# A change to a kernel

A Trainium2 kernel in raw Bass. Each change is traced through the code before it is run; then its result is given, and at the end why.

## The inputs

From the reference program:

~~~python
D_MODEL = 1024
BATCH = 1
SEQ = 256
DEPTH = 2
DEC_BATCH = 8
DEC_SEQ = 4
PAST_LEN = 1024
PAGE_SIZE = 128
N_HEADS = 16
HEAD_DIM = D_MODEL // N_HEADS
KV_HEADS = 4
HEADS_PER_KV = N_HEADS // KV_HEADS
KV_WIDTH = KV_HEADS * HEAD_DIM
ROT_DIM = HEAD_DIM // 4
ROPE_THETA = 500000.0
CMP_BLOCK = 32
SEL_BLOCK = 64
CMP_PER_SEL = SEL_BLOCK // CMP_BLOCK
TOP_N = 8
WINDOW = 512
Q_BLOCK = 64
N_BRANCH = 3
FORCE_BONUS = float(HEADS_PER_KV + 1)
NSA_IN_WIDTH = N_HEADS * HEAD_DIM + 6 * KV_WIDTH + N_BRANCH * N_HEADS
CONV_WIDTH = 3
CONV_DIM = D_MODEL
D_FF = (7 * D_MODEL) // 2
N_EXPERTS = 8
TOP_K = 2
N_ATTN_LAYERS = (DEPTH + 1) // 2
N_CONV_LAYERS = DEPTH // 2
N_DENSE_FFN = (DEPTH + 1) // 2
N_MOE_FFN = DEPTH // 2
EPS = 1e-6
kernel_name = 'nsa_shortconv_moe_hybrid_step'
~~~

The reference program's inputs, by name, type and shape:

~~~text
x_prompt: float32 [1, 256, 1024]
x_sample: float32 [8, 4, 1024]
cache_cmp_kv: float32 [1, 80, 128, 2, 4, 64]
cache_sel_kv: float32 [1, 80, 128, 2, 4, 64]
cache_win_kv: float32 [1, 8, 512, 2, 4, 64]
state_conv: float32 [1, 8, 2, 1024]
page_table: int32 [8, 8]
c_prompt: float32 [1, 1024]
c_sample: float32 [8, 1024]
w_ada: float32 [2, 1024, 6144]
b_ada: float32 [2, 6144]
g_norm_mix: float32 [2, 1024]
g_norm_ffn: float32 [2, 1024]
g_norm_final: float32 [1024]
w_nsa_in: float32 [1, 1024, 2608]
w_nsa_out: float32 [1, 1024, 1024]
w_cmp_k: float32 [1, 32, 64, 64]
pe_cmp_k: float32 [1, 32, 64]
w_cmp_v: float32 [1, 32, 64, 64]
pe_cmp_v: float32 [1, 32, 64]
w_conv_in: float32 [1, 1024, 3072]
w_conv: float32 [1, 3, 1024]
w_conv_out: float32 [1, 1024, 1024]
w_ff_gu: float32 [1, 1024, 7168]
w_ff_down: float32 [1, 3584, 1024]
w_router: float32 [1, 1024, 8]
b_router: float32 [1, 8]
w_moe_gu: float32 [1, 8, 1024, 7168]
w_moe_down: float32 [1, 8, 3584, 1024]
~~~

## The kernel

This version passes the check below. Parts that the changes do not touch are left out, as marked.

~~~python
from contextlib import ExitStack
import concourse.bass as bass
from concourse import mybir
F32 = mybir.dt.float32
F32R = mybir.dt.float32r
I32 = mybir.dt.int32
ALU = mybir.AluOpType
ACT = mybir.ActivationFunctionType
AX = mybir.AxisListType.X
D = 1024
DC = D // 128
SEQ = 256
NB, NT = 8, 4
NTOK = SEQ + NB * NT
HD = 64
FF = 3584
NE = 8
KVW = 256
PROJ = 2560
TAIL = 544
SCALE = HD ** -0.5
BIG = 1.0e30
EPS = 1e-6
RING = 6
SLOT = 2048
SLOTS_E = 128
TILES_E = 42
SPLIT = 3
HALF = SLOT // 2
SPLIT_F = 2
# ... lines 31 to 36 stand in the diff
SPLIT_AT_C = SPLIT_AT_F + TILES_F
TILES_C = 16
SPLIT_AT_M = SPLIT_AT_C + TILES_C
TOK = [(0, 128), (128, 128), (256, 32)]
CONSTS = [("ident", 128), ("causal", 256), ("rot", 128), ("ckcos", 32), ("cksin", 32), ("tcos", 24), ("tsin", 24),
          ("cmpadd", 16), ("cmpmul", 16), ("headsum", 128), ("bonus", 17), ("winmask", 4), ("newmask", 128),
          ("rowtok", 512), ("rowhead", 16), ("before", 289), ("repn", 128), ("vbdmask", 16), ("earlier", 128),
          ("ones", 128), ("iota", 128), ("valid", 3), ("eps", 1)]
AT = {}
_o = 0
for _n, _w in CONSTS:
    AT[_n] = (_o, _w)
    _o += _w
NCONST = _o
class Count:
    def __init__(self, sem):
        self.sem, self.n = sem, 0
    def inc(self, ins):
        ins.then_inc(self.sem, 1)
# ... lines 56 to 58 left out
def trunk(nc, A, O):
    with ExitStack() as ctx:
        def sb(name, shape, dt=F32):
            return ctx.enter_context(nc.sbuf_tensor(name, shape, dt))
        def sem(name):
            return ctx.enter_context(nc.semaphore(name))
        ps = ctx.enter_context(nc.psum_tensor("ps", [128, 8, 512], F32))
# ... lines 66 to 229 left out
        score = smp[:, 68:136].rearrange("p (t j) -> p t j", t=4)
# ... lines 231 to 257 left out
        s_mod_ready = sem("s_mod_ready")
# ... lines 259 to 293 left out
        s_probs_turned = sem("s_probs_turned")
        s_probsT_ready = sem("s_probsT_ready")
        s_pv_done = sem("s_pv_done")
        s_o_taken = sem("s_o_taken")
        s_bank_turned = sem("s_bank_turned")
        s_bank_act = sem("s_bank_act")
        s_bank_dve = sem("s_bank_dve")
        s_cmp_done = sem("s_cmp_done")
        s_sraw_ready = sem("s_sraw_ready")
        s_craw_ready = sem("s_craw_ready")
        s_srot_done = sem("s_srot_done")
        s_pcmp_done = sem("s_pcmp_done")
        s_crow_ready = sem("s_crow_ready")
        s_crow_turned = sem("s_crow_turned")
        s_key0_turned = sem("s_key0_turned")
        s_key0_taken = sem("s_key0_taken")
        s_rot_done = sem("s_rot_done")
        s_ck_ready = sem("s_ck_ready")
        s_seq_scores = sem("s_seq_scores")
# ... lines 313 to 318 stand in the diff
        s_group_pv = sem("s_group_pv")
        s_group_o = sem("s_group_o")
        s_wo_done = sem("s_wo_done")
        s_h_split = sem("s_h_split")
        s_ffn_silu = sem("s_ffn_silu")
        s_ffn_taken = sem("s_ffn_taken")
        s_ffn_act = sem("s_ffn_act")
        s_conv_copied = sem("s_conv_copied")
        s_state_taken = sem("s_state_taken")
        s_u_ready = sem("s_u_ready")
        s_tail_ready = sem("s_tail_ready")
        s_z_ready = sem("s_z_ready")
        s_state_in = sem("s_state_in")
        s_state_turned = sem("s_state_turned")
        s_tail_turned = sem("s_tail_turned")
        s_tail_rows = sem("s_tail_rows")
        s_kv_stored = sem("s_kv_stored")
        s_lgT_done = sem("s_lgT_done")
        s_lgT_taken = sem("s_lgT_taken")
# ... lines 338 to 377 left out
        s_modrow = sem("s_modrow")
# ... lines 379 to 388 left out
        def ada_tile():
            i = len(ada_at)
            ada_at.append(len(stream))
            w = A["w_ada"][i // 24][256 * (i % 4):256 * (i % 4) + 256, 1024 * (i // 4 % 6):1024 * (i // 4 % 6) + 1024]
            stream.append([(0, 128, w.rearrange("(k p) n -> p k n", p=128), 2)])
        for what in FIRST:
            if what == "a":
                ada_tile()
            else:
                c = len(cmp_at)
                cmp_at.append(len(stream))
                stream.append(("page", "cmp", c % 8, c // 8))
        T_GATES = len(stream)
        stream.append([(0, 128, quarter(A["w_nsa_in"][0], 0, 2560, 8, 48), 8)])
        nsa_at = []
        for i in range(2 * TILES_N):
            if i % 2 == 0:
                nsa_at.append(len(stream))
                stream.append([(0, 128, quarter(A["w_nsa_in"][0], 512 * (i // 2 % 2), 512 * (i // 4), 4, 512), 4)])
            if i in ADA_IN_N:
                ada_tile()
# ... lines 410 to 415 stand in the diff
            stream.append(("win", tau, kv))
        T_WO = len(stream)
        for ch in range(2):
            for gp in range(2):
                w = A["w_nsa_out"][0].rearrange("(g r d) n -> g d r n", g=4, r=4)
# ... lines 421 to 427 stand in the diff
            if i < 28:
                w, r0, c0 = A["w_ff_gu"][0], 512 * (i % 2), FF * (i // 2 % 2) + 512 * (i // 4)
            else:
                w, r0, c0 = A["w_ff_down"][0], 512 * ((i - 28) % 7), 512 * ((i - 28) // 7)
            stream.append([(0, 128, quarter(w, r0, c0, 4, 512), 4)])
        T_CI = len(stream)
        for jt in range(2):
            for wh in range(3):
                pair(A["w_conv_in"][0], wh * 1024 + jt * 512)
        T_CO = len(stream)
        for h in range(2):
            for ch in range(2):
                stream.append([(0, 128, quarter(A["w_conv_out"][0], 512 * h, ch * 512, 4, 512), 4)])
        T_MOE = len(stream)
        def by_pool(ent):
            return isinstance(ent, tuple) and ent[:2] == ("page", "sel") and ent[2] % 2 == 1 and ent[3] == 1
        total = [0] * RING
        need = []
        for n, ent in enumerate(stream):
# ... lines 447 to 454 left out
        for n in range(T_MOE):
            if n in ada_at:
                freed.append((s_ada_done, ada_at.index(n) + 1))
# ... lines 458 to 461 left out
                n_read += 1
                freed.append((s_pe_read, n_read))
        def wait_tile(pe, n):
            if need[n] is None:
                pe.wait_ge(s_values_in[stream[n][2] // 2], 128)
            else:
                pe.wait_ge(s_slot[n % RING], need[n])
        def wait_expert_tile(eng, e, i):
            q = (T_MOE + i) % RING
            eng.wait_ge(s_slot[q], e * (16 * TILES_E // RING) + (total[q] + 16 * (i // RING + 1)))
        def slot(n, kc=4):
            w = {2: 1024, 4: 512, 8: 48}[kc]
            return ring[:, n % RING, 0:kc * w].rearrange("p (k n) -> p k n", k=kc)
        def dst_n(ap):
            n = 1
            for d_ in ap.shape[1:]:
                n *= d_
            return n
        def turned(j, dst):
# ... lines 481 to 493 stand in the diff
        def j_keys(tau):
            return J_SEL + 16 * (tau - 1)
        def j_probs(tau):
            return J_SEL + 12 * min(tau + 1, 3) + 4 * tau
        def pages(n):
            return ring[:, n % RING, :].rearrange("p (k n) -> p k n", k=8)
        block = ctx.enter_context(nc.Block())
        @block.sync
        def _(sp):
            sp.dma_start(pgt[:], A["page_table"].rearrange("(o b) p -> o (b p)", o=1)).then_inc(s_pages_in, 16)
            page = {}
            for n, ent in enumerate(stream):
                if n == cmp_at[0]:
                    sp.wait_ge(s_pages_in, 16)
                if isinstance(ent, tuple) and ent[0] == "page":
                    _, kind, b, kv = ent
                    src = A["cache_cmp_kv"] if kind == "cmp" else A["cache_sel_kv"]
                    if kind == "cmp" or kv == 0:
                        page[b] = [sp.value_load(pgt[0:1, b * 8 + j:b * 8 + j + 1], min_val=0, max_val=src.shape[1] - 1)
# ... lines 513 to 517 left out
                if isinstance(ent, tuple) and ent[0] == "page":
                    for j in range(8):
                        sp.dma_start(pages(n)[:, j, :], src[0, bass.ds(page[b][j], 1), :, kv].rearrange("o r g d -> (o r) (g d)")
                                     ).then_inc(s_slot[n % RING], 16)
                    continue
                if isinstance(ent, tuple):
                    _, tau, kv = ent
                    for b2 in range(2):
                        sp.dma_start(pages(n)[:, 4 * b2:4 * b2 + 4, :],
                                     A["cache_win_kv"][0, 2 * tau + b2, :, kv].rearrange("(j p) g d -> p j (g d)", p=128)
# ... lines 528 to 554 left out
        def _(g):
            g.wait_ge(s_wbd_clear, 1)
            for kv, nm_ in enumerate(("w_cmp_k", "w_cmp_v")):
                for g2 in range(2):
                    g.dma_start(wbd[64 * g2:64 * g2 + 64, kv, :, 64 * g2:64 * g2 + 64],
# ... lines 560 to 604 left out
        def _(a):
# ... lines 606 to 613 left out
            for kv, nm_ in enumerate(("pe_cmp_k", "pe_cmp_v")):
                for g2 in range(2):
                    a.dma_start(rowsP[:, kv * 128 + g2 * 64:kv * 128 + g2 * 64 + 64], A[nm_][0]).then_inc(s_rows_in, 16)
# ... lines 617 to 622 left out
            def mod_rows(s):
                a.wait_ge(s_ada_done, 4 * (s + 1))
                if s:
                    a.wait_ge(s_mod_turned, s)
                a.activation(modrow[:].rearrange("p (h n) -> p h n", h=2), mod_out(s), ACT.Copy).then_inc(s_modrow, 1)
# ... lines 628 to 649 left out
            def scale_shift(n):
                lay, v = n // 2, 3 * (n % 2)
                a.wait_ge(s_mod_ready, 6 * lay + v + 2)
# ... lines 653 to 663 left out
            for c in range(16):
# ... lines 665 to 670 left out
                if c in (4, 9):
                    mod_rows(c // 5)
# ... lines 673 to 692 left out
            for t, (_, m) in enumerate(TOK):
# ... lines 694 to 696 left out
            for ct in range(4):
                for i in range(4 * ct + 2, 4 * ct + 6):
                    proj_hi(i)
                    if i in (8, 12, 16):
                        mod_rows(i // 4)
# ... lines 702 to 730 left out
            a.activation(ScP, ScP, ACT.Exp, scale=SCALE).then_inc(s_cscore_exp, 1)
            for g in range(3):
                take_key0(g)
            a.wait_ge(s_sc_shift, 1)
            a.activation(PcG, PcG, ACT.Exp, scale=SCALE).then_inc(s_sc_exp, 1)
            for g in range(3, 12):
                take_key0(g)
            for i in range(34):
                if i < 32:
                    w = 128 * (2 - i // 16)
                    a.wait_ge(s_negmax_ready, i + 1)
                    for k in range(2):
                        a.activation(Ssb[:, i % 3, k * w:k * w + w], Ssb[:, i % 3, k * w:k * w + w], ACT.Exp,
                                     bias=small[:, 8 * (i % 3) + 2 + k:8 * (i % 3) + 3 + k], scale=SCALE,
                                     accum_out=small[:, 8 * (i % 3) + 4 + k:8 * (i % 3) + 5 + k]).then_inc(s_exp_ready, 1)
                if i >= 2:
                    u = i - 2
                    w = 128 * (2 - u // 16)
                    a.wait_ge(s_probs_turned, u + 1)
# ... lines 750 to 755 stand in the diff
                a.wait_ge(s_snegmax, tau + 1)
                for k, (lo, hi) in enumerate(((0, 1056), (1056, 1600))):
                    a.activation(SS[:, lo:hi], SS[:, lo:hi], ACT.Exp, bias=small[:, 38 + k:39 + k], scale=SCALE,
                                 accum_out=small[:, 40 + k:41 + k]).then_inc(s_sexp_ready, 1)
            exps(0)
            take_keys(1)
            for tau in range(4):
                if tau:
                    a.wait_ge(s_group_pv, tau)
                take(j_probs(tau), PT[:, 0:4, :])
                take(j_probs(tau) + 2, PT[:, 8:12, :])
                if tau < 3:
                    exps(tau + 1)
                if tau < 2:
                    take_keys(tau + 2)
            a.wait_ge(s_group_pv, 4)
            squares(1, range(3))
            ffn_hi(0)
            ffn_hi(1)
            squares(1, range(3, DC))
            deviation(1)
# ... lines 777 to 784 stand in the diff
                    j = i // 4
                    a.wait_ge(s_tile_done, 2 * (SPLIT_AT_F + 4 * j + 2))
                    if j >= 2:
                        a.wait_ge(s_ffn_act, j - 1)
                    else:
                        a.wait_ge(s_h_split, 8)
                    a.activation(sgF[:, j % 2], ps[:, 0:4, 0:NTOK], ACT.Silu).then_inc(s_ffn_silu, 1)
            conv_hi(0)
            squares(2, range(4, DC))
            a.dma_start(strow, A["state_conv"][0].rearrange("b j d -> (b j) d")).then_inc(s_state_in, 16)
            deviation(2)
            conv_hi(1)
            scale_shift(2)
            for i in range(2, TILES_C):
                conv_hi(i)
                k = (i - 3) // 2
                if i % 2 == 1 and k in (0, 1, 3, 4):
                    wh, jt = k % 3, k // 3
                    a.wait_ge(s_tile_done, 2 * (SPLIT_AT_C + 2 * k + 2))
                    b0 = 4 * (k % 2)
# ... lines 805 to 876 left out
        def _(v):
            ch = Count(s_dve_chain)
            def link(ins):
                ch.inc(ins)
                ch.wait(v)
# ... lines 882 to 897 left out
            def fold(s):
                lay, k = s // 6, s % 6
                v.wait_ge(s_mod_turned, s + 1)
                m = modT[:, lay, k]
                ins = v.tensor_tensor(m.rearrange("p (j h) s -> p j h s", h=2),
                                      mod_in(s).rearrange("p h (j r) -> p j h r", j=4)[:, :, :, 0:9],
                                      b_adaT[:, lay, 8 * k:8 * k + 8].rearrange("p (j h) -> p j h", h=2).unsqueeze(3
                                                                              ).to_broadcast([128, 4, 2, 9]), ALU.add)
                if k in (1, 4):
                    link(ins)
                    g_ = (g_mixT, g_ffnT)[k // 4]
                    ins = v.scalar_tensor_tensor(out=m, in0=m, scalar=1.0, in1=g_[:, lay].unsqueeze(2).to_broadcast([128, 8, 9]),
                                                 op0=ALU.add, op1=ALU.mult)
                ins.then_inc(s_mod_ready, 1)
# ... lines 912 to 918 left out
            def sample_scale_shift(n):
                lay, k = n // 2, 3 * (n % 2)
                v.wait_ge(s_mod_ready, 6 * lay + k + 2)
# ... lines 922 to 926 left out
                for t in range(NT):
                    ins = v.tensor_tensor(hS[:, :, :, t], nS[:, :, :, t], modT[:, lay, k, :, 1:9], ALU.add)
# ... lines 929 to 933 left out
            def norm_split(n, xh, xl, half=None):
                lay, k = n // 2, 3 * (n % 2)
                v.wait_ge(s_mod_ready, 6 * lay + k + 2)
# ... lines 937 to 939 left out
                for c in range(DC + 1):
                    if c < DC:
# ... lines 942 to 946 left out
                        ins = v.tensor_tensor(hS, nS, modT[:, lay, k, c, 1:9].unsqueeze(2).to_broadcast([128, NB, NT]), ALU.add)
# ... lines 948 to 959 left out
            def residual(lay, k, src, cs=range(DC)):
                v.wait_ge(s_mod_ready, 6 * lay + k + 1)
                for c in cs:
                    y = src(c)
                    ys = small[:, 64 + 32 * (c % 2):96 + 32 * (c % 2)]
                    v.scalar_tensor_tensor(out=xT[:, c, 0:SEQ], in0=y[:, 0:SEQ], scalar=modT[:, lay, k, c, 0:1],
                                           in1=xT[:, c, 0:SEQ], op0=ALU.mult, op1=ALU.add)
# ... lines 967 to 969 left out
                    v.tensor_tensor(xT[:, c, SEQ:], xT[:, c, SEQ:], ys, ALU.add).then_inc(s_x_ready, 1)
            def raw_keys(hh):
                kv, half = hh // 2, hh % 2
                raw = (kraw, vraw)[kv]
                v.wait_ge(s_cmp_done, hh + 1)
                if half == 0:
                    link(v.tensor_copy(peb[:, kv:kv + 1], ps[:, 6, 256:257]))
                v.tensor_scalar(raw[:, half], ps[:, 6, 0:256], peb[:, kv:kv + 1], None, ALU.add).then_inc(s_sraw_ready, 1)
            def rope_cmp(dst, raw, rot, g, n, o):
# ... lines 979 to 983 left out
                return v.tensor_tensor(f(dst), f(dst), f(ckt[:, o:o + g * n]), ALU.add)
            normalize(0)
            for c in range(16):
# ... lines 987 to 998 left out
                if c in (6, 11):
                    fold(c // 7)
# ... lines 1001 to 1037 left out
            def rope(grp, upto, ts=range(3)):
                v.wait_ge(s_proj_act, upto)
                v.wait_ge(s_proj_dve, upto)
                for t in ts:
# ... lines 1042 to 1063 left out
                    for x1, x2, tv, co, si in parts:
                        v.tensor_tensor(x1, tv[0], tv[1], ALU.subtract)
                        ins = v.tensor_tensor(x2, tv[2], tv[3], ALU.add)
                    ins.then_inc(s_rope_done, 1)
                    v.wait_ge(s_rope_done, 3 * grp + t + 1)
            for i in range(2, 20):
                proj_lo(i)
                if i in (10, 14, 17):
                    fold(2 + (i - 10) // 3)
# ... lines 1073 to 1079 left out
            for t, (_, m) in enumerate(TOK):
# ... lines 1081 to 1083 left out
            for t, (_, m) in enumerate(TOK):
# ... lines 1085 to 1089 left out
            for i in range(12):
                if i == 8:
                    v.wait_ge(s_crow_turned, 1)
                    v.tensor_scalar(praw[:, 0], ps[:, 7, 0:16], peb[:, 0:1], None, ALU.add)
                    v.tensor_scalar(praw[:, 1], ps[:, 7, 16:32], peb[:, 1:2], None, ALU.add).then_inc(s_craw_ready, 1)
# ... lines 1095 to 1131 left out
            for t in range(2):
                sc = ScP[:, t, :].rearrange("p (c g n) -> p c g n", c=8, g=2)
                for g2 in range(2):
                    ins = v.tensor_tensor(sc[:, :, g2, :],
                                          ps[:, CSBANK[g2], 256 + 64 * t:320 + 64 * t].rearrange("p (c n) -> p c n", c=8),
                                          ca[:, t].unsqueeze(1).to_broadcast([128, 8, 8]), ALU.add)
            link(ins)
            link(v.tensor_reduce(mxc, s32, AX, ALU.max))
# ... lines 1140 to 1144 left out
            for t in range(4):
                ins = v.tensor_reduce(grow[:, t, :], gtmp[:, t].rearrange("p h b -> p b h"), AX, ALU.add)
            link(ins)
            link(v.tensor_reduce(mx4, PcG, AX, ALU.max))
# ... lines 1149 to 1154 left out
            link(v.tensor_reduce(smc, s32, AX, ALU.add))
            link(v.tensor_scalar_max(smc, smc, 1e-30))
            link(v.reciprocal(smc, smc))
            for t in range(2):
                gv = vP[:, t, 512:560].rearrange("p (g k r b) -> p g k r b", g=2, k=2, r=4)
                for gp in range(2):
                    for k in range(2):
                        mv = smc[:, 16 * t:16 * t + 16].rearrange("p (g r k) -> p g r k", g=2, k=2)[:, gp, :, k]
                        ins = v.tensor_tensor(mv, mv, gv[:, gp, k, :, 0], ALU.mult)
            link(ins)
            v.tensor_tensor(s32, s32, smc.unsqueeze(2).to_broadcast([128, 32, 8]), ALU.mult).then_inc(s_cprob_ready, 1)
            v.wait_ge(s_cprob_turned, 1)
            v.tensor_copy(PTc[:], ps[:, 5, 0:256].rearrange("p (t n) -> p t n", t=2)).then_inc(s_cprobT_ready, 1)
            rf = [rank[:, i].rearrange("p t j i -> p (t j) i") for i in range(2)]
            sn = selneg.rearrange("p t j -> p (t j)")
            def select(i):
                if i == 0:
                    v.wait_ge(s_sc_exp, 1)
                    link(v.tensor_reduce(sm4, PcG, AX, ALU.add))
                    link(v.reciprocal(sm4, sm4))
                    v.tensor_tensor(PcG, PcG, sm4.unsqueeze(2).to_broadcast([128, 4, 32]), ALU.mult).then_inc(s_cprobs, 1)
# ... lines 1176 to 1182 stand in the diff
                    si_ = score[:, t].unsqueeze(1).to_broadcast([128, 17, 17])
                    sj_ = score[:, t].unsqueeze(2).to_broadcast([128, 17, 17])
                    v.tensor_tensor(rank[:, 0, t], si_, sj_, ALU.is_gt)
                    link(v.tensor_tensor(rank[:, 1, t], si_, sj_, ALU.is_equal))
                    link(v.tensor_tensor(rank[:, 1, t], rank[:, 1, t], C("before").rearrange("p (j i) -> p j i", j=17), ALU.mult))
                if i == 9:
                    link(v.tensor_tensor(rf[0], rf[0], rf[1], ALU.add))
                if i == 10:
                    link(v.tensor_reduce(sn, rf[0], AX, ALU.add))
                if i == 11:
                    v.tensor_scalar(sn, sn, 7.5, -BIG, ALU.is_gt, ALU.mult)
                    link(v.tensor_tensor(PcG, PcG, grow[:, :, 0].unsqueeze(2).to_broadcast([128, 4, 32]), ALU.mult))
            for i in range(35):
                if i < 32:
                    t = 1 - i // 16
                    w = 128 * (t + 1)
                    Sv = Ssb[:, i % 3, 0:2 * w].rearrange("p (k n) -> p k n", k=2)
                    mx, nm = small[:, 8 * (i % 3):8 * (i % 3) + 2], small[:, 8 * (i % 3) + 2:8 * (i % 3) + 4]
                    v.wait_ge(s_scores_done, i + 1)
                    if i >= 3:
                        v.wait_ge(s_probs_turned, i - 2)
                    v.tensor_tensor(Sv, ps[:, i % 3, 0:2 * w].rearrange("p (k n) -> p k n", k=2),
                                    C("causal")[:, 256 - w:256].unsqueeze(1).to_broadcast([128, 2, w]), ALU.add
                                    ).then_inc(s_scores_taken, 1)
                    v.wait_ge(s_scores_taken, i + 1)
                    link(v.tensor_reduce(mx, Sv, AX, ALU.max))
                    v.tensor_scalar_mul(nm, mx, -SCALE).then_inc(s_negmax_ready, 1)
                if 1 <= i < 33:
                    u = i - 1
                    t, hh = 1 - u // 16, u % 16
                    gp, r, g2 = hh // 8, (hh // 2) % 4, hh % 2
                    w = 128 * (t + 1)
                    Sv = Ssb[:, u % 3, 0:2 * w].rearrange("p (k n) -> p k n", k=2)
                    sm, rg = small[:, 8 * (u % 3) + 4:8 * (u % 3) + 6], small[:, 8 * (u % 3) + 6:8 * (u % 3) + 8]
                    v.wait_ge(s_exp_ready, 2 * (u + 1))
                    link(v.reciprocal(rg, sm))
                    h = gp * 8 + g2 * 4 + r
                    link(v.tensor_tensor(rg, rg, vP[:, t, 512 + 3 * h + 1:512 + 3 * h + 3], ALU.mult))
                    v.tensor_tensor(Sv, Sv, rg.unsqueeze(2).to_broadcast([128, 2, w]), ALU.mult).then_inc(s_probs_ready, 1)
                if i >= 3 and (i - 3) % 2 == 1:
                    u = i - 3
                    t, c = 1 - u // 16, (u % 16) // 2
# ... lines 1225 to 1230 stand in the diff
                v.wait_ge(s_group_scores, tau + 1)
                v.tensor_tensor(SS[:, 0:1024].rearrange("p (j n) -> p j n", j=16),
                                ps[:, 0:2, :].rearrange("p a (j n) -> p (a j) n", n=64),
                                selneg[:, tau, 0:16].unsqueeze(2).to_broadcast([128, 16, 64]), ALU.add)
                v.scalar_tensor_tensor(out=SS[:, 1024:1056], in0=ps[:, 3, 0:32], scalar=selneg[:, tau, 16:17], in1=nm_,
                                       op0=ALU.add, op1=ALU.add)
                v.tensor_copy(SS[:, 1060:1568], ps[:, 2, 4:512])
                v.tensor_tensor(SS[:, 1056:1060], ps[:, 2, 0:4], C("winmask"), ALU.add)
                link(v.tensor_tensor(SS[:, 1568:1600], ps[:, 3, 32:64], nm_, ALU.add))
                v.tensor_reduce(small[:, 36:37], SS[:, 0:1056], AX, ALU.max)
                link(v.tensor_reduce(small[:, 37:38], SS[:, 1056:1600], AX, ALU.max))
                v.tensor_scalar_mul(small[:, 38:40], small[:, 36:38], -SCALE).then_inc(s_snegmax, 1)
            shift(0)
            take_keys(1)
            for tau in range(4):
                SS = SS2[tau % 2]
                v.wait_ge(s_sexp_ready, 2 * (tau + 1))
                link(v.reciprocal(small[:, 42:44], small[:, 40:42]))
                link(v.tensor_tensor(small[:, 42:44], small[:, 42:44], grow[:, tau, 1:3], ALU.mult))
# ... lines 1250 to 1266 left out
                            c0 = 128 + b2 * 64 + gp * 32 + g2 * 16
                            t0 = SEQ + (2 * tau + b2) * NT
                            ins = v.tensor_copy(oT[p_, 4 * gp:4 * gp + 4, t0:t0 + NT],
                                                ps[p_, 7, c0:c0 + 16].rearrange("p (r t) -> p r t", t=NT))
                ins.then_inc(s_group_o, 1)
            def from_wo(c):
                v.wait_ge(s_wo_done, c + 1)
                return ps[:, c % 6, :]
            v.wait_ge(s_group_o, 4)
            def ffn_lo(i):
                v.wait_ge(s_split_hi, 2 * (SPLIT_AT_F + i + 1))
                v.tensor_tensor(flo[:, i % SPLIT_F, :], ring[:, ffn_at[i] % RING, :], fhi[:, i % SPLIT_F, :].bitcast(F32),
                                ALU.subtract).then_inc(s_lo_ready, 2)
            def from_dn(c):
                v.wait_ge(s_tile_done, 2 * (SPLIT_AT_F + 28 + 7 * (c // 4 + 1)))
                return ps[:, c, :]
            residual(0, 2, from_wo, range(3))
            ffn_lo(0)
            ffn_lo(1)
            residual(0, 2, from_wo, range(3, DC))
# ... lines 1287 to 1294 stand in the diff
                    j = (i - 5) // 4
                    sg = sgF[:, j % 2]
                    v.wait_ge(s_ffn_silu, j + 1)
                    v.wait_ge(s_tile_done, 2 * (SPLIT_AT_F + 4 * j + 4))
                    v.tensor_tensor(sg, sg, ps[:, 4:8, 0:NTOK], ALU.mult).then_inc(s_ffn_taken, 1)
                    v.wait_ge(s_ffn_taken, j + 1)
                    link(v.tensor_copy(actFh[:, 4 * j:4 * j + 4, :], sg))
                    v.tensor_tensor(actFl[:, 4 * j:4 * j + 4, :], sg, actFh[:, 4 * j:4 * j + 4, :].bitcast(F32),
                                    ALU.subtract).then_inc(s_ffn_act, 1)
            def conv_lo(i):
                v.wait_ge(s_split_hi, 2 * (SPLIT_AT_C + i + 1))
                v.tensor_tensor(clo[:, i % SPLIT_F, :], ring[:, (T_CI + i) % RING, :], chi[:, i % SPLIT_F, :].bitcast(F32),
                                ALU.subtract).then_inc(s_lo_ready, 2)
            conv_lo(0)
            residual(0, 5, from_dn, range(4, DC))
            norm_split(2, cTh, cTl, lambda: conv_lo(1))
            conv_lo(2)
            link(v.memset(uP[:, :, 0:2], 0.0))
            v.wait_ge(s_state_turned, 1)
# ... lines 1314 to 1324 left out
            def outer(c):
# ... lines 1326 to 1330 left out
                for j in (1, 2):
                    v.scalar_tensor_tensor(out=ct_[:, 0:SEQ], in0=uP[:, c, j:j + SEQ], scalar=w_convT[:, j, c:c + 1],
                                           in1=ct_[:, 0:SEQ], op0=ALU.mult, op1=ALU.add)
                    link(v.scalar_tensor_tensor(out=cS, in0=uS[:, c, :, j:j + NT], scalar=w_convT[:, j, c:c + 1],
                                                in1=cS, op0=ALU.mult, op1=ALU.add))
# ... lines 1336 to 1379 left out
            v.tensor_tensor(lg[:, 0:2, :], ps[:, 7, 288:304].rearrange("p (t e) -> p t e", t=2),
                            br[:].unsqueeze(1).to_broadcast([128, 2, 8]), ALU.add)
            link(v.tensor_tensor(lg[0:32, 2, :], ps[0:32, 7, 304:312], br[0:32, :], ALU.add))
# ... lines 1383 to 1389 left out
            link(v.tensor_tensor(rkA[:], rkA[:], rkB[:], ALU.add))
            link(v.tensor_reduce(selE, rkA[:], AX, ALU.add))
# ... lines 1392 to 1394 left out
            link(v.tensor_reduce(mE[:, 0:3], lg[:], AX, ALU.max))
# ... lines 1396 to 1404 left out
            link(v.tensor_reduce(mE[:, 4:7], cw, AX, ALU.add))
# ... lines 1406 to 1410 left out
            link(v.tensor_reduce(mE[:, 12:13], ps[:, 7, 344:352], AX, ALU.max))
# ... lines 1412 to 1434 left out
            def add_share(g, c):
                v.wait_ge(s_share_done, g * 8 + (c + 1))
                v.tensor_tensor(yacc[:, c, :], yacc[:, c, :], ps[:, 6 if c < 4 else 6 + c % 2, 0:NTOK], ALU.add
# ... lines 1438 to 1442 left out
            def experts(rnd):
# ... lines 1444 to 1459 left out
                with v.Fori(0, NE) as e0:
                    e = e0 + NE * rnd
                    for i in range(TILES_E):
# ... lines 1463 to 1475 left out
                        if i == 19:
                            v.wait_ge(s_weights_turned, e + 1)
                            v.tensor_scalar(DT[:], ps[:, 7, 0:NTOK], 0.0, None, ALU.is_gt)
                            v.tensor_reduce(slotw, ps[:, 7, 0:NTOK], AX, ALU.add).then_inc(s_scatter_ready, 1)
# ... lines 1480 to 1518 left out
        def _(pe):
# ... lines 1520 to 1538 left out
            pe.wait_ge(s_x_ready, 8)
            def norm(n, cs=range(DC)):
                for c in cs:
                    if n and c == 0:
                        pe.wait_ge(s_std_ready, n)
                    pe.wait_ge(s_sq_ready, 8 * n + c + 1)
                    ins = mm(ps[:, SSBANK[n], 0:NTOK], C("ones"), nT[:, c, :], c, DC)
                    if c == 7:
                        ins.then_inc(s_ss_done, 1)
            def h_ready(n):
                pe.wait_ge(s_h_prompt, 8 * (n + 1))
                pe.wait_ge(s_h_sample, n + 1)
            def turn_mod(s):
                pe.wait_ge(s_modrow, s + 1)
                if s:
                    pe.wait_ge(s_mod_ready, s)
                for h in range(2):
                    ins = pe.transpose(mod_in(s)[:, h, :], modrow[:, 128 * h:128 * h + 128], ident)
                ins.then_inc(s_mod_turned, 1)
# ... lines 1558 to 1565 stand in the diff
                        for j in range(4):
                            c0 = 256 * j + n * h
                            out = (mod_out(s)[:, h, :] if pieces == 2 else ps[:, MOD_BANK[s], 0:256])[32 * j:32 * j + 32]
                            ins = mm(out, csP[:, kc, :], slot(ada_at[i], 2)[:, kk, c0:c0 + n], kc, 8)
                ins.then_inc(s_ada_done, 1)
            jb = [0]
            def bank_free():
                j = jb[0]
                jb[0] += 1
                back = 4 if j < J_SEL else 3
                if j >= J_SEL + 3 or 4 <= j < J_SEL:
                    q = j - back
                    pe.wait_ge(s_bank_act if q % 2 == 0 else s_bank_dve, q // 2 + 1)
                return TURN_BANK[j % 4] if j < J_SEL else 4 + (j - J_SEL) % 3
            def copied():
                pe.wait_ge(s_bank_act, (jb[0] + 1) // 2)
                pe.wait_ge(s_bank_dve, jb[0] // 2)
            def turn_cache(t):
                n = cmp_at[t]
# ... lines 1585 to 1596 left out
            for hh in range(4):
                kv, half = hh // 2, hh % 2
                for what in FIRST[7 * hh:7 * hh + 7] if hh < 2 else FIRST[14:20] if hh == 2 else FIRST[20:]:
                    if what == "a":
                        ada_step(na)
                        na += 1
                    else:
                        turn_cache(nc_)
                        if nc_ in (5, 10):
                            turn_mod(nc_ // 6)
# ... lines 1607 to 1621 left out
                for l in range(32):
                    ins = mm(ps[:, 6, 0:nblk], wbd[:, kv, l, :], Tmain[:, l, 0:nblk], l, 32)
# ... lines 1624 to 1633 left out
            pe.wait_ge(s_mod_ready, 2)
            pe.wait_ge(s_proj_split, 2)
            pe.wait_ge(s_ck_ready, 1)
            def project(ct):
# ... lines 1638 to 1642 left out
                for kc in range(8):
# ... lines 1644 to 1652 left out
                    if kc % 2 == 1:
                        ins.then_inc(s_tile_done, 1)
                        if i in (7, 11, 15):
                            turn_mod(2 + (i - 7) // 4)
                        if i in ADA_IN_N:
                            ada_step(8 + ADA_IN_N.index(i))
# ... lines 1659 to 1664 left out
            pe.wait_ge(s_mod_ready, 5)
# ... lines 1666 to 1673 left out
            for kv in range(2):
                src = Ttail[:, kv, :].rearrange("p (n l) -> p n l", l=32)
                for l in range(32):
                    ins = mm(ps[0:16, 6, 128 * kv:128 * kv + 128], src[:, :, l], wbd[:, kv, l, :], l, 32)
# ... lines 1678 to 1757 left out
            for i in range(35):
# ... lines 1759 to 1776 left out
                    ins.then_inc(s_probs_turned, 1)
                if i == 3:
                    pe.wait_ge(s_cprobs, 1)
                    mm(ps[:, 7, 0:128], C("headsum"), PcG.rearrange("p t n -> p (t n)"), 0, 1).then_inc(s_importance, 1)
                if i >= 3:
                    u = i - 3
                    t, hh = 1 - u // 16, u % 16
                    c, g2 = hh // 2, hh % 2
                    bank = 5 + (u // 2) % 2
                    pe.wait_ge(s_probsT_ready, u + 1)
                    if g2 == 0:
                        if u >= 4:
                            pe.wait_ge(s_o_taken, u // 2 - 1)
                        pe.matmul(ps[:, bank, 0:128], Vbd[:, c, :], PTc[:, t, :], start=True, stop=False,
                                  skip_group_check=True)
                    g_ = 2 * (c // 4) + g2
                    for k in range(2):
                        for kt in range(t + 1):
                            c0 = 256 * k + 64 * g_
                            ins = pe.matmul(ps[64 * g2:64 * g2 + 64, bank, 0:128], vP[:, kt, c0:c0 + 64],
# ... lines 1797 to 1802 stand in the diff
                pe.transpose(ps[:, 7, 128:256], osb, ident).then_inc(s_osb_turned, 1)
            def scores(tau):
                if tau:
                    copied()
                    pe.wait_ge(s_snegmax, tau)
                for part in range(5):
                    for b2 in range(2):
                        b = 2 * tau + b2
                        for gp in range(2):
                            o_ = slice(32 * (2 * b2 + gp), 32 * (2 * b2 + gp) + 32)
                            q_ = qbd[:, b, 32 * gp:32 * gp + 32]
                            if part == 0:
                                ins = mm(ps[o_, 0, :], q_, TS[:, tau % 2, b2, gp, 0:512], 0, 1)
                            elif part == 1:
                                ins = mm(ps[o_, 1, :], q_, TS[:, tau % 2, b2, gp, 512:1024], 0, 1)
                            elif part == 2:
                                ins = mm(ps[o_, 2, :], q_, TW[:, tau % 2, b2, gp, :], 0, 1)
                            elif part == 3:
                                ins = mm(ps[o_, 3, 0:32], q_, kTn[:, gp, 0, :], 0, 1)
# ... lines 1822 to 1884 left out
            def wo_bank(ch):
                def f(b):
                    c = 4 * ch + b
                    if c >= 6:
                        pe.wait_ge(s_x_ready, 8 + c - 5)
                    return ps[:, c % 6, 0:NTOK]
                return f
            for ch in range(2):
                dense(T_WO + 2 * ch, lambda kc: oT[:, kc, :], wo_bank(ch), s_wo_done)
            norm(1, (6, 7))
            def split_mm(out, hi, lo, xh, xl, first, last):
                pe.matmul(out, hi, xh, start=first, stop=False)
                pe.matmul(out, hi, xl, start=False, stop=False)
                return pe.matmul(out, lo, xh, start=False, stop=last)
            def w_block(hi, lo, i, k, b):
                c0 = 512 * k + 128 * b
                return hi[:, i % SPLIT_F, c0:c0 + 128], lo[:, i % SPLIT_F, c0:c0 + 128]
            for i in range(28):
                j, u, half = i // 4, (i // 2) % 2, i % 2
# ... lines 1904 to 1913 stand in the diff
                        pe.wait_ge(s_h_split, kc + 1)
                    for b in range(4):
                        ins = split_mm(ps[:, 4 * u + b, 0:NTOK], *w_block(fhi, flo, i, k, b), hTh[:, kc, :], hTl[:, kc, :],
# ... lines 1917 to 1933 stand in the diff
                for i in range(7):
                    t = 28 + 7 * ch + i
                    if t == 40:
                        norm(2, range(4))
                    pe.wait_ge(s_lo_ready, 2 * (SPLIT_AT_F + t + 1))
                    if ch == 0:
                        pe.wait_ge(s_ffn_act, i + 1)
                    for kc in range(4):
                        m = 4 * i + kc
                        for b in range(4):
                            ins = split_mm(ps[:, 4 * ch + b, 0:NTOK], *w_block(fhi, flo, t, kc, b), actFh[:, m, :], actFl[:, m, :],
                                           m == 0, m == 27)
                    ins.then_inc(s_tile_done, 2)
            norm(2, range(4, DC))
            pe.wait_ge(s_std_ready, 3)
            for i in range(12):
                k, half = i // 2, i % 2
                if i == 2:
                    pe.wait_ge(s_state_in, 16)
# ... lines 1953 to 2026 left out
            def gather(g):
                pe.wait_ge(s_picked, g + 1)
                for h in range(2):
                    for t, (_, m) in enumerate(TOK):
# ... lines 2031 to 2128 left out
def constants():
# ... lines 2130 to 2165 left out
    for tau in range(4):
# ... lines 2167 to 2182 left out
    return np.concatenate([t[n] for n, _ in CONSTS], 1)
# ... lines 2184 to 2203 left out
~~~

## The check

Each version is built for the chip and then run in the instruction-level simulator with its race detector on. The run must end, and the outputs must be finite and agree with the reference within bounds. A version can fail by a data race, a semaphore race, a deadlock, NaN or inf, wrong values, a read of memory that it has not written, or a refusal by the build. The simulator fills memory that was never written with NaN and refuses most reads of bytes that still belong to an earlier tile.

## Change 1, to the kernel above

~~~diff
--- before.py
+++ after.py
@@ -31,6 +31,7 @@
 TURN_BANK = [3, 4, 5, 7]
 FIRST = ["a", "c", "a", "c", "a", "c", "c"] * 2 + ["a", "c", "a", "c", "c", "c"] + ["c"] * 4
 ADA_IN_N = range(2, 14)
+ADA_IN_P = [5, 6, 7, 8, 14, 15, 16, 17, 23, 24, 25, 26]
 TILES_F = 42
 TILES_N = 10
 SPLIT_AT_F = TILES_N
@@ -313,6 +314,7 @@
         s_group_scores = sem("s_group_scores")
         s_cprobs = sem("s_cprobs")
         s_importance = sem("s_importance")
+        s_importance_taken = sem("s_importance_taken")
         s_snegmax = sem("s_snegmax")
         s_sexp_ready = sem("s_sexp_ready")
         s_group_probs = sem("s_group_probs")
@@ -410,6 +412,9 @@
         T_SEL = len(stream)
         tile_k, tile_v = {}, {}
         for kv, tau in ((0, 0), (0, 1), (1, 0), (0, 2), (1, 1), (0, 3), (1, 2), (1, 3)):
+            if (kv, tau) == (0, 1):
+                for _ in ADA_IN_P:
+                    ada_tile()
             (tile_k, tile_v)[kv][tau] = len(stream)
             for b in (2 * tau, 2 * tau + 1):
                 stream.append(("page", "sel", b, kv))
@@ -421,7 +426,7 @@
                 stream.append([(64 * g2, 64, w[2 * gp + g2][:, :, ch * 512:ch * 512 + 512], 4) for g2 in range(2)])
         T_FU = len(stream)
         for i in range(TILES_F):
-            if 2 <= i < 28 and i % 4 in (2, 3):
+            if 2 <= i < 16 and i % 4 in (2, 3):
                 ada_tile()
                 ada_tile()
             ffn_at.append(len(stream))
@@ -481,13 +486,13 @@
             np_, n = dst.shape[0], dst_n(dst)
             src = ps[0:np_, TURN_BANK[j % 4] if j < 64 else 4 + (j - 64) % 3, 0:n]
             return src if len(dst.shape) == 2 else src.rearrange("p (k n) -> p k n", n=dst.shape[2])
-        MOD_BANK = [0, 1, 6, 7, 6]
+        MOD_BANK = [0, 1, 6, 7, 6, 7, 7, 7]
         def mod_out(s):
-            if s < 5:
+            if s < 8:
                 return ps[:, MOD_BANK[s], 0:256].rearrange("p (h n) -> p h n", h=2)
             return ps[:, 4:6, 288:416]
         def mod_in(s):
-            if s < 5:
+            if s < 8:
                 return ps[:, MOD_BANK[s], 256:512].rearrange("p (h n) -> p h n", h=2)
             return ps[:, 0:2, 288:416]
         J_SEL = 64
@@ -750,6 +755,8 @@
                     if u >= 2:
                         a.wait_ge(s_pv_done, u - 1)
                     a.activation(PTs[:, u % 2, 0:2 * w], ps[:, 3 + u % 2, 0:2 * w], ACT.Copy).then_inc(s_probsT_ready, 1)
+                if i in (10, 19, 28):
+                    mod_rows(4 + i // 9)
             a.wait_ge(s_pv_done, 32)
             def exps(tau):
                 SS = SS2[tau % 2]
@@ -777,8 +784,8 @@
             scale_shift(1)
             for i in range(2, TILES_F):
                 ffn_hi(i)
-                if i < 28 and i % 4 == 2:
-                    mod_rows(5 + i // 4)
+                if i < 16 and i % 4 == 2:
+                    mod_rows(8 + i // 4)
                 if i == 39:
                     squares(2, range(4))
                 if i < 28 and i % 4 == 3:
@@ -1176,7 +1183,9 @@
                 if i == 4:
                     v.wait_ge(s_importance, 1)
                     link(v.memset(score[:, :, 16:17], 0.0))
-                    link(v.tensor_reduce(score[:, :, 0:16], ps[:, 7, 0:128].rearrange("p (t n c) -> p t n c", t=4, c=2), AX, ALU.add))
+                    v.tensor_reduce(score[:, :, 0:16], ps[:, 7, 0:128].rearrange("p (t n c) -> p t n c", t=4, c=2), AX, ALU.add
+                                    ).then_inc(s_importance_taken, 1)
+                    v.wait_ge(s_importance_taken, 1)
                     link(v.tensor_tensor(score, score, C("bonus").unsqueeze(1).to_broadcast([128, 4, 17]), ALU.add))
                 if 5 <= i < 9:
                     t = i - 5
@@ -1225,6 +1234,8 @@
                     v.wait_ge(s_pv_done, u + 1)
                     v.tensor_copy(oT[:, c, 128 * t:128 * t + 128], ps[:, 5 + (u // 2) % 2, 0:128]).then_inc(s_o_taken, 1)
                 select(i)
+                if i in (12, 21, 30):
+                    fold(4 + i // 10)
             def shift(tau):
                 SS = SS2[tau % 2]
                 nm_ = C("newmask").rearrange("p (t n) -> p t n", t=4)[:, tau]
@@ -1287,8 +1298,8 @@
             norm_split(1, hTh, hTl)
             for i in range(2, TILES_F):
                 ffn_lo(i)
-                if i < 32 and i % 4 == 0:
-                    fold(4 + i // 4)
+                if i < 20 and i % 4 == 0:
+                    fold(7 + i // 4)
                 if i == 38:
                     residual(0, 5, from_dn, range(4))
                 if i % 4 == 1 and 5 <= i <= 29:
@@ -1558,8 +1569,10 @@
             def ada_step(i, pieces=1):
                 s, n = i // 4, 256 // pieces
                 wait_tile(pe, ada_at[i])
-                if i % 4 == 0 and s == 4:
-                    pe.wait_ge(s_mod_ready, 3)
+                if i % 4 == 0 and s in (4, 6, 7):
+                    pe.wait_ge(s_mod_ready, 3 if s == 4 else s)
+                if i == 20:
+                    pe.wait_ge(s_importance_taken, 1)
                 for kk in range(2):
                     kc = 2 * (i % 4) + kk
                     for h in range(pieces):
@@ -1797,6 +1810,10 @@
                                             PTs[:, u % 2, (k * (t + 1) + kt) * 128:(k * (t + 1) + kt) * 128 + 128],
                                             start=False, stop=(k == 1 and kt == t), skip_group_check=True)
                     ins.then_inc(s_pv_done, 1)
+                if i in ADA_IN_P:
+                    ada_step(20 + ADA_IN_P.index(i))
+                if i in (11, 20, 29):
+                    turn_mod(4 + i // 9)
             pe.wait_ge(s_o_taken, 16)
             def turn_out(tau):
                 pe.wait_ge(s_osb_ready, tau + 1)
@@ -1904,10 +1921,10 @@
                 pe.wait_ge(s_lo_ready, 2 * (SPLIT_AT_F + i + 1))
                 if j and half == 0:
                     pe.wait_ge(s_ffn_taken if u else s_ffn_silu, j)
-                if i % 4 == 2:
-                    pe.wait_ge(s_modrow, 6 + j)
+                if i % 4 == 2 and j < 4:
+                    pe.wait_ge(s_modrow, 9 + j)
                 if j and i % 4 == 0:
-                    pe.wait_ge(s_mod_ready, 5 + j)
+                    pe.wait_ge(s_mod_ready, min(8 + j, 12))
                 for k in range(4):
                     kc = 4 * half + k
                     if i < 2:
@@ -1917,17 +1934,17 @@
                                        kc == 0, kc == 7)
                     if k == 3:
                         ins.then_inc(s_tile_done, 2)
-                    if (i % 4, k) == (0, 3):
+                    if (i % 4, k) == (0, 3) and j < 4:
                         if j:
                             pe.wait_ge(s_ffn_taken, j)
-                        ada_step(20 + 4 * j, 2)
-                        ada_step(21 + 4 * j, 2)
-                    if (i % 4, k) == (1, 1):
-                        ada_step(22 + 4 * j, 2)
-                        ada_step(23 + 4 * j, 2)
-                    if (i % 4, k) == (3, 1):
+                        ada_step(32 + 4 * j, 2)
+                        ada_step(33 + 4 * j, 2)
+                    if (i % 4, k) == (1, 1) and j < 4:
+                        ada_step(34 + 4 * j, 2)
+                        ada_step(35 + 4 * j, 2)
+                    if (i % 4, k) == (3, 1) and j < 4:
                         pe.wait_ge(s_ffn_silu, j + 1)
-                        turn_mod(5 + j)
+                        turn_mod(8 + j)
             for ch in range(2):
                 pe.wait_ge(s_ffn_taken if ch else s_ffn_silu, 7)
                 pe.wait_ge(s_mod_ready, 12)
~~~

### Trace

1. The hunks in order.
 - `ADA_IN_P` holds 12 loop indices. `s_importance_taken` is a new semaphore.
 - The stream gets 12 ada tiles between the `(0, 0)` and `(0, 1)` entries. The FFN range shrinks to `2 <= i < 16`.
 - `MOD_BANK` gains 7, 7, 7, and the limits in `mod_out` and `mod_in` become 8.
 - ACT: `mod_rows(4 + i // 9)` at 10, 19, 28, and FFN `mod_rows(8 + i // 4)`.
 - DVE: the importance reduce increments the new semaphore. `fold(4 + i // 10)` runs at 12, 21, 30, and FFN `fold(7 + i // 4)`.
 - PE: waits in `ada_step`, ada steps and turns in the attention loop, and renumbered FFN waits, steps and turns.

2. Tile counts. Before, FFN indices 2,3,6,7,...,26,27 are 14 values, two tiles each: 28 tiles for mods 5 to 11. Now 2,3,6,7,10,11,14,15 give 16 tiles for mods 8 to 11, and 12 new ones serve mods 5, 6, 7. The total is 28 again, so `T_MOE` keeps its value. `ada_tile` numbers by `len(ada_at)`, so the new tiles are 20 to 31 and the FFN ones 32 to 47. `ada_step(20 + ADA_IN_P.index(i))` gives 20..31, and `ada_step(32 + 4 * j, 2)` through `35 + 4 * j` give 32..47 for j = 0..3. The numbers meet.

3. Can the ring supply these tiles? Entry `(0, 0)` puts two pages and one window tile at `T_SEL`..`T_SEL+2`; ada 20 is at `T_SEL+3`. With `RING = 6`, ada 23 at `T_SEL+6` needs the first key page freed. ACT runs `take_key0(g)` for all twelve g (2 pages and a window, four groups each) before its `for i in range(34)` loop, and PE needs that loop's exponentials early on. So the key-0 turns come before PE's i=5. Later ada tiles are freed by `s_ada_done`, at index + 1, in step order. The `(0, 1)` tiles come after, and `take_keys(1)` follows the loop. The freeing lines 458 to 461 and Pool's queue are left out; nothing printed contradicts this order.

4. Bank 7 in the attention loop. Scores are read from `ps[:, i % 3]`, turned probabilities from banks 3 and 4, and PV goes to banks 5 and 6. Bank 7 holds importance in columns 0:128, written by PE at i=3. `mod_out(5)` is columns 0:256 of the same bank. Could ada step 20 at i=5 overwrite importance or collide with its read? `if i == 20: pe.wait_ge(s_importance_taken, 1)` waits for the increment on the `tensor_reduce` itself, its only reader. DVE then waits on that semaphore before `score` is reused, and the memset was already linked.

5. Can that wait block? DVE i=4 needs `s_scores_done` 5 (PE i=4), `s_probs_turned` 2 (PE i=3), `s_exp_ready` 8 (ACT i=3), `s_pv_done` 2 (PE i=4, u=1) and `s_importance` 1 (PE i=3). None needs PE beyond i=4, so PE at the end of i=5 gets its value.

6. Accumulation of s=5: steps 20..23 at i=5,6,7,8. Each has kk=0,1, so kc runs 0..7; `mm(..., kc, 8)` starts at kc=0. Outputs are `[32*j:32*j+32]` by 256 columns with `c0 = 256*j`. Would another start in bank 7 clear the bits midway? The printed PE work between goes to banks 5 and 6, and the printed readers place scores and turns in banks 0 to 4. The PSUM page makes the zero region one bank by the quadrants written, so the four j groups are independent and PV groups are untouched.

7. First handshake. ACT i=10: `mod_rows(5)` waits `s_ada_done` 24 (PE i=8) and `s_mod_turned` 5 (earlier), reads columns 0:256 and increments `s_modrow` to 6. Its loop inputs are `s_negmax_ready` 11, hence DVE i=10 and scores 11 of PE i=10, plus `s_probs_turned` 9, u=8, and `s_pv_done` 7 (PE i=9). The line turning u on PE is left out; ACT's loop takes u=i-2 and PE's PV u=i-3, so it fits PE i=10. PE's i=11 needs `s_probsT_ready` 9, which ACT issues before `mod_rows(5)`. Then `turn_mod(5)` waits `s_modrow` 6 and `s_mod_ready` 5 and writes columns 256:512. DVE i=12 runs `fold(5)` after `s_mod_turned` 6. No cycle.

8. Middle trip, s=6. Does ada step 24 at PE i=14 touch bank 7 while DVE reads it in `fold(5)`? It waits `s_mod_ready` = s = 6, which is the increment on the last instruction of `fold(5)`; with k=5 the fold is the single add that reads PSUM. Steps 24..27 are at 14..17, `mod_rows(6)` at ACT 19 waits 28, `turn_mod(6)` is at PE 20 and `fold(6)` at DVE 21.

9. Last trip, s=7. Steps 28..31 at 23..26, the first after `s_mod_ready` 7. `fold(6)` has k=0. ACT 28 waits 32, PE 29 turns s=7, DVE 30 folds it. Here k=1 links the add, then increments after the multiply, giving 8. After the loop `pe.wait_ge(s_o_taken, 16)` needs DVE's i=34 copy, behind `fold(7)` at 30. So later bank 7 users, such as `ps[:, 7, 128:256]` in `turn_out`, come after the last reader.

10. Older users of bank 7: mod 3 was folded at DVE's projection i=17, and PE has waited `s_mod_ready` 5. `modrow` is rewritten by ACT only after `s_mod_turned` s, so PE's read is over. The `modT` slices for lay 0 k=5 and lay 1 k=0,1 have no printed reader before `residual(0, 5, ...)` and `norm_split(2, ...)`. Whether `modrow` or `csP` shares bytes with attention buffers stands in left-out lines. `csP` must stay live until the FFN in either version.

11. FFN, j=0: steps 32, 33 at (0,3), 34, 35 at (1,1). ACT i=2 runs `mod_rows(8)`, needing `s_ada_done` 36 and `s_mod_turned` 8. PE i=2 waits `s_modrow` 9, which that gives. At (3,1) `turn_mod(8)` waits `s_modrow` 9 and `s_mod_ready` 8. DVE i=4: `fold(8)` gives 9, and PE i=4 waits min(9, 12) = 9. The preceding `ffn_lo(4)` supplies its `s_lo_ready` wait.

12. FFN, j=3: steps 44..47, ACT i=14 gives `mod_rows(11)`, `s_modrow` 12 = 9+3. DVE i=16 folds 11, giving 12; PE at j=4 waits 12. For j=5, 6 the minimum stays 12 and the `j < 4` guards drop mod work on PE, as `i < 16` and `i < 20` do on ACT and DVE. Then `pe.wait_ge(s_mod_ready, 12)` passes.

13. Region for mods 8 to 11: `ps[:, 4:6, 288:416]` at j>0 is written after `s_ffn_taken` j, and u=1 products start after `s_modrow` 9+j. Turns into banks 0, 1 follow `s_ffn_silu` j+1, and the next u=0 start follows the fold. At j=0 `s_h_split` is past 4 before the first ada write, so the residual reads of banks 4 and 5 are over.

14. Legality and semaphores: `s_importance_taken`, `s_mod_ready` and `s_ada_done` are each incremented by one engine. The new operands are forms already present, transposes and matmuls into PSUM, with DVE taking one PSUM input.

15. Weighing: no printed line leads to a fault. The riskiest new access is ada step 20 over the importance columns of bank 7, closed by `pe.wait_ge(s_importance_taken, 1)`; next comes reuse of that bank for s=6 and 7, closed by the `s_mod_ready` wait. What remains is hidden aliasing or Pool order. The forecast is a pass.

Verdict before the run: it passes the check (chance of passing: 84 in 100).

### Result

The version passed the check. It also gave the right result on a Trainium2 chip.

## Why change 1 passed

A near version deadlocked:

~~~text
DeadlockException: Deadlock detected!
simulate(): machine quiescent with 5 timeline(s) still parked — deadlock:
  Core 0: PE waits for ACT, ACT waits for PE.
  The program has branches, so an instruction said to be still to come may never run.
  Core 0: PE is stuck at I-12599 (EventSemaphore, just before kernel.py:1567): s_modrow (Sem249) is 5 and must be >= 6. ACT I-5264 (Activation, kernel.py:632) would add 1, but comes 1 instruction after I-5263, where ACT is stuck; 6 more instructions would add to it.
[cut]
~~~

From that version to this one:

~~~diff
--- before.py
+++ after.py
@@ -757,5 +757,5 @@
                     a.activation(PTs[:, u % 2, 0:2 * w], ps[:, 3 + u % 2, 0:2 * w], ACT.Copy).then_inc(s_probsT_ready, 1)
                 if i in (10, 19, 28):
-                    mod_rows(5 + i // 10)
+                    mod_rows(4 + i // 9)
             a.wait_ge(s_pv_done, 32)
             def exps(tau):
@@ -1814,5 +1814,5 @@
                     ada_step(20 + ADA_IN_P.index(i))
                 if i in (11, 20, 29):
-                    turn_mod(4 + i // 10)
+                    turn_mod(4 + i // 9)
             pe.wait_ge(s_o_taken, 16)
             def turn_out(tau):
~~~

The easiest break was the mod number at each loop trip: three engines compute it by separate formulas. Here they agree. `mod_rows(4 + i // 9)` at i = 10, 19, 28 gives 5, 6, 7. `turn_mod(4 + i // 9)` at 11, 20, 29 gives 5, 6, 7, and `fold(4 + i // 10)` at 12, 21, 30 gives the same. PE finishes each mod's four steps at i = 8, 17, 26, so `s_ada_done` holds 24, 28, 32 as `a.wait_ge(s_ada_done, 4 * (s + 1))` asks.

In the near version ACT took `5 + i // 10`, giving 6, 6, 7, and PE took `4 + i // 10`, giving 5, 6, 6. At i = 10 ACT asked for `s_ada_done` 28 while PE had made 24, and for `s_mod_turned` 6 while it was 5. PE at i = 11 stood in `turn_mod(5)` before I-12599, `s_modrow` 5 needing 6, which ACT's I-5264 would have added. I-5263 is likely one of those ACT waits; the message does not say which.

Bank 7 is kept right by `pe.wait_ge(s_importance_taken, 1)` and, for mods 6 and 7, the `s_mod_ready` wait. The deciding rule, from the code, is that a wait must be met by work that does not itself stand behind that wait, on its own engine or through another engine's waits.

The trace in hindsight. The forecast was right. Step 7 decided it, with steps 8 and 9 for the later trips: they matched `s_ada_done` 24, 28, 32 with the `mod_rows`, `turn_mod` and `fold` numbers. Step 10 is false in "mod 3 was folded at DVE's projection i=17": `fold(2 + (i - 10) // 3)` gives mod 3 at i = 14 and mod 4 at 17. Step 13 is false in "`s_h_split` is past 4": the last wait there, at kc = 3, asks for 4. Neither changes a conclusion. Steps 3, 7 and 10 touched left-out lines (slot freeing, the turn of u on PE, aliasing of `modrow` and `csP`); the passing check and chip run showed no fault from them in those runs.

To carry over. When work is moved into a loop whose trips pick an index by integer division, tabulate that index on every engine at each trip, and compare each wait's threshold with the increments placed before it.
